# A change to a kernel

A Trainium2 kernel in raw Bass. Each change is traced through the code before it is run; then its result is given, and at the end why.

## The inputs

From the reference program:

~~~python
D_MODEL = 1024
BATCH = 1
SEQ = 256
DEPTH = 1
HEAD_DIM = 64
MIX_WIDTH = D_MODEL
RWKV_WIDTH = MIX_WIDTH // 2
MOBA_WIDTH = MIX_WIDTH - RWKV_WIDTH
RWKV_HEADS = RWKV_WIDTH // HEAD_DIM
MOBA_HEADS = MOBA_WIDTH // HEAD_DIM
DECAY_LORA = max(32, int(round(1.8 * D_MODEL ** 0.5 / 32)) * 32)
AAA_LORA = max(32, int(round(1.8 * D_MODEL ** 0.5 / 32)) * 32)
GATE_LORA = max(32, int(round(0.6 * D_MODEL ** 0.8 / 32)) * 32)
RWKV_LN_EPS = 64e-5
RWKV_PROJ = 3 * RWKV_WIDTH + DECAY_LORA + AAA_LORA + GATE_LORA
MOBA_PROJ = 3 * MOBA_WIDTH
IN_COLS = RWKV_PROJ + MOBA_PROJ
MOBA_BLOCK = 256
MOBA_TOPK = 3
MOBA_QUERY_CHUNK = 16
N_EXPERTS = 32
TOP_K = 4
D_FF = D_MODEL
SWIGLU_LIMIT = 7.0
SWIGLU_ALPHA = 1.702
EXPERT_ROWS = 128
NORM_EPS = 1e-6
N_MIXERS = 2
N_MEM = 256
MEM_HEADS = 4
MEM_HD = 64
SB_HEADS = 12
SB_HD = 64
SB_BLOCK = 128
HG_HEADS = 6
HG_DK = 128
HG_DV = 128
HG_CHUNK = 64
D_FF_2 = 4 * D_MODEL
D_MIX = SB_HEADS * SB_HD + MEM_HEADS * MEM_HD
LN_EPS = 1e-5
def setup_inputs(seed=0):
    out = dict(first_inputs(seed))
    for name, value in second_inputs(seed + 1).items():
        if name != "x":
            out[name + "_2"] = value
    return out
def setup_inputs(seed=0):
    import zlib
    import numpy as np
    out = dict(_drawn_inputs(seed))
    spreads = {}
    factors = {'norm1_g': 3.438,
     'rwkv_w_up': 8.0,
     'rwkv_k_k': 25.269,
     'rwkv_k_a': 3.539,
     'rwkv_ln_g': 18.589,
     'rwkv_ln_b': 45.591,
     'q_norm_g': 8.0,
     'k_norm_g': 8.0,
     'b_router': 30.878,
     'b_gate_up': 62.231,
     'b_down': 64.0,
     'ln_ffn_b_2': 2.782,
     'norm2_g': 4.894}
    for name, (base, spread) in spreads.items():
        noise = np.random.default_rng([zlib.crc32(name.encode()), seed]).standard_normal(out[name].shape)
        drawn = base * np.exp(spread * noise) if base else spread * noise
        out[name] = __import__('jax').numpy.asarray(drawn.astype(out[name].dtype))
    for name, factor in factors.items():
        out[name] = (out[name] * factor).astype(out[name].dtype)
    return out
~~~

## The kernel

This version passes the check below. Parts that the changes do not touch are left out, as marked.

~~~python
from contextlib import ExitStack
import math
import numpy as np
import concourse.bass as bass
from concourse import mybir
F32 = mybir.dt.float32
I32 = mybir.dt.int32
ALU = mybir.AluOpType
ACT = mybir.ActivationFunctionType
AX = mybir.AxisListType
P = 128
D = 1024
T = 256
KT = D // P
TT = T // P
# ... lines 16 to 21 left out
FF = 1024
# ... lines 23 to 29 left out
RING = 9
PRO_RING = 4
FILL = [4, 5, 6, 7, 0, 1, 8, 2, 3]
POST_SLOTS = [7, 0, 1, 8]
SLOT = 4096
UNROLL = 3
CHUNKS_E = 6
N_MOE = E_N * CHUNKS_E
TOP_K = 4
N_ITEM = E_N + (T * TOP_K - 1) // CAP + 1
N_PRO = 22
LEVELS = [1, 2, 4, 8, 16, 32, 64]
ROW = {}
_r = 0
for _name, _n in [("b_ada", 48), ("c", 8), ("norm1_g", 8), ("norm2_g", 8), ("mu", 15), ("w0", 4), ("a0", 4),
                  ("k_k", 4), ("k_a", 4), ("r_k", 4), ("ln_g", 4), ("ln_b", 4), ("qn", 1), ("kn", 1)]:
    ROW[_name] = _r
    _r += _n
N_ROWS = _r
ROW2 = {"lnm_g": N_ROWS, "lnm_b": N_ROWS + 8, "lnf_g": N_ROWS + 16, "lnf_b": N_ROWS + 24}
N_ROWS2 = 32
N_FIRST = ROW["norm2_g"]
MILESTONES = {
    "tensor": [
        "par_turned", "xss", "mod_turned", "par2_turned", "lora_w", "lora_a", "lora_g", "kkss", "bonss", "qkss", "vturned",
        "biki_turned", "shift_0", "shift_1", "wsh_spread", "logits", "ranks",
    ],
# ... lines 57 to 68 stand in the diff
    def __init__(self, eng, sem):
        self.eng, self.sem, self.n = eng, sem, 0
    def add(self, ins):
        self.n += 1
        ins.then_inc(self.sem, 1)
    def wait(self):
        self.eng.wait_ge(self.sem, self.n)
    def link(self, ins):
        self.add(ins)
        self.wait()
def build(nc, a, out):
    ctx = ExitStack()
    with ctx:
        def sb(name, shape, dt=F32):
            return ctx.enter_context(nc.sbuf_tensor(name, shape, dt))
        sems = {}
        def S(name):
            if name not in sems:
                sems[name] = ctx.enter_context(nc.semaphore(name))
            return sems[name]
        passed = {e: 0 for e in MILESTONES}
        def mark(name):
            e = next(e for e in MILESTONES if name in MILESTONES[e])
            assert MILESTONES[e][passed[e]] == name, (e, name)
            passed[e] += 1
            return S(f"{e}_milestones"), 1
        def at(name):
            e = next(e for e in MILESTONES if name in MILESTONES[e])
            return S(f"{e}_milestones"), MILESTONES[e].index(name) + 1
        ring = sb("ring", [P, RING, SLOT])
# ... lines 99 to 127 left out
        ln_st = sb("ln_st", [P, TT, 2, 6])
        ln_mv = sb("ln_mv", [P, TT, 2])
# ... lines 130 to 148 left out
        hT = ring[:, 8, 0:KT * T].rearrange("p (k t) -> p k t", k=KT)
        tok = sb("tok", [P, TT, D])
        yT = sb("yT", [P, KT, T])
        work = sb("work", [P, 6560])
        psum = ctx.enter_context(nc.psum_tensor("psum", [P, 8, 512], F32))
        def B(i):
            return psum[:, i, :]
        ws = ring[:, 4:8, :].rearrange("p a b -> p (a b)")
        def view(base, off, shape):
            n = int(np.prod(shape))
            v = base[:, off:off + n]
            if len(shape) == 1:
                return v
            names = "abcd"[:len(shape)]
            kw = {names[i]: shape[i] for i in range(len(shape))}
            return v.rearrange(f"p ({' '.join(names)}) -> p {' '.join(names)}", **kw)
        hT_f = hT[:, :, :].rearrange("p a b -> p (a b)")
        tok_f = tok[:, :, :].rearrange("p a b -> p (a b)")
        work_f = work[:, :]
# ... lines 168 to 182 left out
        praw = [view(work_f, 0, [4, T + 1]), view(work_f, 1028, [4, T + 1])]
        qk = view(work_f, 2056, [8, T])
        vm = view(work_f, 4104, [TT, RW])
        s0 = view(work_f, 5128, [RT, HD])
        bonus = view(work_f, 5384, [RT, T])
# ... lines 188 to 190 left out
        sc_p = [view(work_f, 0, [2, 3 * P]), view(ring[:, 8, :], 0, [2, 3 * P])]
        pt_p = view(work_f, 768, [2, 3 * P])
        ktr = [view(ws, 0, [8, 2 * P]), view(ws, 12032, [8, 2 * P])]
        atr = [view(ws, 2048, [8, P]), view(ws, 14080, [8, P])]
        y_inv = [view(ws, 3072, [8, HD]), view(work_f, 4096, [8, HD])]
        rr, uu = view(ws, 9984, [8, HD]), view(ws, 10496, [8, HD])
        diag = [view(work_f, 1024 * c, [8, HD]) for c in range(2)]
        off = [view(work_f, 1024 * c + 512, [8, HD]) for c in range(2)]
        bt = [view(work_f, 2048 + 512 * c, [8, HD]) for c in range(2)]
        x_inv = [view(work_f, 3072, [8, HD]), view(ws, 15104, [8, HD])]
        xt_inv = [view(work_f, 3584, [8, HD]), view(ws, 15616, [8, HD])]
        w2 = view(work_f, 4608, [8, HD])
# ... lines 203 to 207 left out
        wl = view(work_f, 2056, [3, RW])
        b_down = view(work_f, 0, [D])[0:E_N, :]
# ... lines 210 to 213 left out
        ada_last = [view(work_f, o, [512]) for o in (3072, 4736)]
        mod_acc = ([ring[:, 8, KT * T + 512 * i:KT * T + 512 * (i + 1)] for i in range(4)]
                   + [sb("mod_acc4", [P, 512])[:, :]])
        x2sq = view(work_f, 1024, [KT, T])
        shift_d = view(work_f, 5384, [KT, P])
        act = view(work_f, 2048, [4, 2, CAP])
        act_tm = view(work_f, 2560, [512])
        xe = view(work_f, 3072, [4, 2, CAP])
        ended = yT[0:1, 2:8, :].rearrange("p a b -> p (a b)").rearrange("p (g e) -> p g e", g=N_ITEM)
        x_tm = yT[:, 0:2, :].rearrange("p a b -> p (a b)")
        ye = view(work_f, 3584, [512])
        sel = view(work_f, 4096, [TT, CAP])
        selw = view(work_f, 4224, [TT, 2, CAP])
        selT = view(work_f, 4480, [T])
        gt = view(work_f, 4736, [512])
        ut = view(work_f, 5248, [512])
        sgm = view(work_f, 5760, [512])
        one_e = view(work_f, 6272, [CAP])
        bgu = sb("bgu", [P, 512])[:, :]
        mem_tok = view(ws, 9984, [TT, D])
        memT = view(tok_f, 0, [KT, T])
        ws2 = ring[:, 3:7, :].rearrange("p a b -> p (a b)")
        sbq = view(ws2, 0, [6, T])
        sbk = view(ws2, 1536, [6, T])
        sbv = view(ws2, 3072, [TT, SB_W])
        qm = view(ws2, 4608, [2, T])
        ms = view(ws2, 5120, [4, T])
        mpt = view(ws2, 6144, [4, T])
        ee = [view(ws2, 7168 + 1024 * i, [2, 512]) for i in range(2)]
        sp = [view(ws2, 9216 + 1024 * i, [2, 512]) for i in range(2)]
        ln_rows = [view(ws2, 11264 + 1024 * j, [D]) for j in range(4)]
# ... lines 245 to 250 stand in the diff
        def by_four(v):
            return v.rearrange("p (c q) -> p q c", c=4)
        def chunk_cols(w, c0, n):
            return w[:, c0:c0 + n].rearrange("(k p) n -> p k n", p=P)
        W_IN = [(1536, LORA), (512, 512), (0, 512), (1024, 512), (1824, 512), (2336, 512), (2848, 512)]
        MOBA_SMALL = [16, 52]
        PRO = ([("ada", i) for i in range(4)] + [("in", 0), ("in", 1)]
               + [v for i in range(5) for v in (("ada", 4 + i), ("in", 2 + i))]
               + [("mem", 0), ("ada", 9), ("out", 0), ("out", 1), ("ada", 10), ("ada", 11)])
        assert len(PRO) == N_PRO
        def pos(kind, i):
            return PRO.index((kind, i))
        def on_dve(n):
            return PRO[n][0] == "ada" and 4 <= PRO[n][1] < 9
        def halves_before(n):
            return 2 * sum(not on_dve(x) for x in range(n))
        def ada_rows(s):
            return ring[:, s, :].rearrange("p (k n) -> p k n", k=2)
        def pro_slot(n):
            return (n + 2) % PRO_RING
        def slot8(s, n=512):
            return ring[:, s, 0:KT * n].rearrange("p (k n) -> p k n", k=KT)
        def moe_slot(m):
            return FILL[m % RING]
        W_SB = [[(2304, T), (0, T)], [(768, 512)], [(256, 512)], [(1280, 512)], [(1792, 512)]]
        N_POST = len(W_SB) + 2 + 8 + 8
        def moe_loads(s):
            return sum(moe_slot(m) == s for m in range(N_MOE))
        def post_slot(n):
            return POST_SLOTS[n % 4]
        def post_count(n):
            return sum(len(W_SB[x]) if x < len(W_SB) else 1 for x in range(n % 4, n + 1, 4))
        block = ctx.enter_context(nc.Block())
        @block.sync
        def _(sp_):
# ... lines 286 to 292 left out
            load(tok[:, :, :], a["x"][0].rearrange("(i p) d -> p i d", p=P), S("x_in"))
            for n in range(N_PRO):
# ... lines 295 to 305 left out
                elif kind == "in":
                    c0, w = W_IN[i]
                    load(slot8(s, w), chunk_cols(a["w_in"][0], c0, w), S(f"pro_in{s}"))
# ... lines 309 to 322 left out
            def moe_src(e, j):
                if j < 4:
                    h, c0 = j // 2, 2 * (j % 2)
                    return a["w_gate_up"][0, e, 512 * h:512 * (h + 1), :].rearrange(
                        "(p c) n -> p c n", c=4)[:, c0:c0 + 2, :]
                return a["w_down"][0, e, 512 * (j - 4):512 * (j - 3), :].rearrange("(p c) n -> p c n", c=4)
            def moe_src_dyn(e, j):
                if j < 4:
                    h, c0 = j // 2, 2 * (j % 2)
                    return a["w_gate_up"][0, bass.ds(e, 1), 512 * h:512 * (h + 1), :].rearrange(
                        "o (p c) n -> p (o c) n", c=4)[:, c0:c0 + 2, :]
                return a["w_down"][0, bass.ds(e, 1), 512 * (j - 4):512 * (j - 3), :].rearrange(
                    "o (p c) n -> p (o c) n", c=4)
            def moe_dst(m):
                s, j = moe_slot(m), m % CHUNKS_E
                return ring[:, s, :].rearrange("p (k n) -> p k n", k=2 if j < 4 else 4)
            for m in range(RING):
# ... lines 340 to 346 left out
                load(moe_dst(m), moe_src(m // CHUNKS_E, m % CHUNKS_E), S(f"moe_in{moe_slot(m)}"))
# ... lines 348 to 357 left out
            with sp_.Fori(0, full) as i:
                for c in range(step):
# ... lines 360 to 363 left out
                    load(moe_dst(m), moe_src_dyn(i * UNROLL + m // CHUNKS_E, m % CHUNKS_E),
                         S(f"moe_in{moe_slot(m)}"))
            for c in range(full * step, N_MOE - RING):
# ... lines 367 to 370 left out
                load(moe_dst(m), moe_src(m // CHUNKS_E, m % CHUNKS_E), S(f"moe_in{moe_slot(m)}"))
            g_early = last_of(E_N - 2)
            g = last_of(E_N - 1)
            for n in range(N_POST):
                s = post_slot(n)
# ... lines 376 to 385 left out
                else:
                    sp_.wait_ge(S("down_used"), 2 * (n - 18))
                if n < 5:
                    c = 0
                    for c0, w in W_SB[n]:
                        load(slot8(s)[:, :, c:c + w], chunk_cols(a["w_in_sb_2"][0], c0, w), S(f"moe_in{s}"))
                        c += w
                elif n < 7:
                    load(slot8(s), chunk_cols(a["w_out_2"][0], 512 * (n - 5), 512), S(f"moe_in{s}"))
                elif n < 15:
                    load(slot8(s), chunk_cols(a["w_up_2"][0], 512 * (n - 7), 512), S(f"moe_in{s}"))
                else:
                    r0 = 512 * (n - 15)
                    load(ring[:, s, :].rearrange("p (k n) -> p k n", k=4),
                         a["w_down_2"][0, r0:r0 + 512, :].rearrange("(k p) n -> p k n", p=P), S(f"moe_in{s}"))
            for i in range(TT):
                for h in range(2):
                    sp_.wait_ge(S("out_ready"), 2 * i + h + 1)
                    nc.sync.dma_start(out[0, i * P:(i + 1) * P, 512 * h:512 * (h + 1)],
                                      tok[:, i, 512 * h:512 * (h + 1)]).then_inc(S("out_stored"), 16)
            sp_.wait_ge(S("out_stored"), 16 * 4)
        @block.gpsimd
        def _(g):
# ... lines 409 to 430 left out
            ch.wait()
# ... lines 432 to 456 left out
            ch.wait()
# ... lines 458 to 464 left out
            ch.wait()
# ... lines 466 to 489 left out
        def _(pe):
# ... lines 491 to 497 left out
            for b in range(4):
                for k in (2 * b, 2 * b + 1):
                    for i in range(TT):
                        last = tr(bank2(4 + b)[:, k % 2, i * P:(i + 1) * P], tok[:, i, k * P:(k + 1) * P])
# ... lines 502 to 533 left out
            def mod_sum(x, bank, c0):
                pe.wait_ge(S("mod_acc"), x - 3)
                for j in range(4):
                    last = mm(B(bank)[:, c0 + j:c0 + j + 1], mod_acc[x - 4][:, j * P:(j + 1) * P], ones[:, 0:1],
                              start=True, stop=True)
                last.then_inc(S("mod_sum"), 1)
            def proj(n, job):
# ... lines 541 to 543 left out
                for half in range(2):
                    if job >= 4:
                        pe.wait_ge(S("proj_copied"), job - 3)
                    bank = 1 + job % 4
                    if job == 1:
                        pe.wait_ge(S("memT_ready"), 4)
                    for jj in range(2):
                        j = 2 * half + jj
# ... lines 552 to 554 left out
                        for k in range(KT):
                            last = mm(bank2(bank)[0:m, jj, :], w[:, k, j * P:j * P + m], hT[:, k, :],
                                      start=k == 0, stop=k == KT - 1)
                    last.then_inc(S("halves_used"), 1)
                    job += 1
                return job
            pe.wait_ge(*at("h_ready"))
            pe.wait_ge(S("h_ready_d"), 1)
            job = 0
            for n in (4, 5, 6):
                job = proj(n, job)
# ... lines 566 to 578 left out
            job = proj(7, job)
# ... lines 580 to 592 left out
            for n in (8, 9):
                if n == 8:
                    pe.wait_ge(*at("g_copied"))
                job = proj(n, job)
            def vm_rows(half, ks):
                for k in ks:
                    last = mm(B([1, 4][half]), hT[:, k, half * P:(half + 1) * P], slot8(pro_slot(pos("in", 6)))[:, k, :],
                              start=k == 0, stop=k == KT - 1)
                return last
            def qk_spread(pair, bank):
                for jj in range(2):
                    mm(bank2(bank)[:, jj, :], bc16[0:16, 4 * pair + 2 * jj:4 * pair + 2 * jj + 2, :].rearrange(
# ... lines 605 to 725 left out
            def wkv_keys(c, half):
                for q, par_, m, p0 in heads:
                    if m // 2 == half:
# ... lines 729 to 856 left out
            def w_out_part(n, half, ks):
                for jj in range(2):
                    j = 2 * half + jj
                    for k in ks:
                        last = mm(bank2(4 + 2 * (n - 18) + half)[:, jj, :], slot8(pro_slot(pos("out", n - 18)))[:, k, j * P:(j + 1) * P],
                                  yT[:, k, :], start=k == 4 and jj == 0, stop=k == 3, skip_group_check=True)
# ... lines 863 to 896 left out
            pe.wait_ge(*at("shift_out"))
# ... lines 898 to 916 left out
            def gather(g):
                pe.wait_ge(S("e_sel"), g)
                for ti in range(TT):
                    for h in range(2):
                        last = mm(B(0)[CAP * h:CAP * (h + 1), :], sel[:, ti, :],
                                  tok[:, ti, 512 * h:512 * (h + 1)], start=ti == 0, stop=ti == TT - 1)
# ... lines 923 to 952 left out
            def expert(pieces, landed, passes):
                slots = [moe_slot(m) for m in pieces]
                n = pe.value_load(passes, min_val=1, max_val=T // CAP)
                with pe.Fori(0, n):
# ... lines 957 to 966 left out
                    def gate_up(k, u):
                        w = ring[:, slots[k // 2], :].rearrange("p (k n) -> p k n", k=2)
                        for h in range(2):
                            c0 = FF * u + 512 * h
                            ins = mm(B(1 + u)[CAP * h:CAP * (h + 1), :], xe[:, k % 4, k // 4, :],
                                     w[:, k % 2, c0:c0 + 512], start=False, stop=k == KT - 1)
# ... lines 973 to 1000 left out
                    for k in range(KT):
                        if k % 4 == 0:
                            landed(4 + k // 4)
                        w = ring[:, slots[4 + k // 4], :].rearrange("p (k n) -> p k n", k=4)
# ... lines 1005 to 1011 left out
            with pe.Fori(0, rounds) as i:
                for j in range(UNROLL):
                    pieces = range(CHUNKS_E * j, CHUNKS_E * (j + 1))
                    def landed(c):
                        m = pieces[c]
                        pe.wait_ge(S(f"moe_in{moe_slot(m)}"), i * (16 * per_round) + 16 * (m // RING + 1))
                    expert(pieces, landed, npass[0:1, bass.ds(i * UNROLL + j, 1)])
            for e in range(rounds * UNROLL, E_N):
                pieces = range(CHUNKS_E * e, CHUNKS_E * (e + 1))
                def landed(c):
                    pe.wait_ge(S(f"moe_in{moe_slot(pieces[c])}"), 16 * (pieces[c] // RING + 1))
# ... lines 1023 to 1027 left out
            def arrived2(n):
                pe.wait_ge(S(f"moe_in{post_slot(n)}"), 16 * (moe_loads(post_slot(n)) + post_count(n)))
            def post_w(n):
                return slot8(post_slot(n))
# ... lines 1032 to 1037 left out
            def lin_rows(j, n, c0):
                b = job_bank(j)
                arrived2(n)
                for jj in range(2):
                    for k in range(KT):
                        if j == 0 and jj == 0:
                            pe.wait_ge(S("x3"), k + 1)
                        last = mm(bank2(b)[:, jj, :], post_w(n)[:, k, c0 + jj * P:c0 + (jj + 1) * P], xT[:, k, :],
# ... lines 1046 to 1102 left out
            for b in range(4):
                for jj in range(2):
                    for i in range(TT):
                        k = 2 * b + jj
                        last = tr(B(2 + b)[:, (i * 2 + jj) * P:(i * 2 + jj + 1) * P], xT[:, k, i * P:(i + 1) * P])
# ... lines 1108 to 1143 left out
            arrived2(4)
# ... lines 1145 to 1163 left out
            for i in range(TT):
                for h in range(2):
                    if i == 0:
                        arrived2(5 + h)
# ... lines 1168 to 1174 left out
                    if i == 1 and h == 0:
                        pe.wait_ge(S("ln_xn"), 2)
                        for k in range(KT):
                            last = tr(B(k // 4)[:, (k % 4) * P:(k % 4 + 1) * P], tok[:, 0, k * P:(k + 1) * P])
                        last.then_inc(S("ln_turned"), 1)
            def up_first(job, i):
                for jj in range(2):
                    for k in range(KT):
                        if job == 0 and jj == 0 and i == 1:
                            pe.wait_ge(S("x4_d" if k & 2 else "x4_a"), k // 4 * 2 + k % 2 + 1)
                        c0 = (2 * job + jj) * P
                        last = mm(bank2(job)[:, jj, i * P:(i + 1) * P], post_w(7)[:, k, c0:c0 + P],
                                  xT[:, k, i * P:(i + 1) * P], start=k == 0, stop=k == KT - 1)
                return last
            arrived2(7)
            pe.wait_ge(S("x4_first"), 1)
            up_first(0, 0)
            for k in range(KT):
                if k % 4 == 0:
                    pe.wait_ge(S("ln_xn"), 3 + k // 4)
                last = tr(B(2 + k // 2)[:, (k % 2) * P:(k % 2 + 1) * P], tok[:, 1, k * P:(k + 1) * P])
                if k % 2 == 1:
                    last.then_inc(S("ln_turned"), 1)
            up_first(1, 0)
            for job in range(2):
                up_first(job, 1).then_inc(S("up_done"), 1)
            job = 2
            for n in range(8, 15):
                arrived2(n)
                w = post_w(n)
                for half in range(2):
                    if job >= 4:
                        pe.wait_ge(S("up_read"), job - 3)
                    b = job % 4
                    for jj in range(2):
                        for k in range(KT):
                            c0 = (2 * half + jj) * P
                            last = mm(bank2(b)[:, jj, :], w[:, k, c0:c0 + P], xT[:, k, :],
# ... lines 1213 to 1241 stand in the diff
            A = nc.scalar.activation
            def dma(dst, src, sem):
                nc.scalar.dma_start(dst, src).then_inc(sem, 16)
            def rows(name):
                v = a[name]
                v = v[0] if len(v.shape) == 2 else v[0].rearrange("a b -> (a b)")
                return v.rearrange("(r c) -> r c", c=P)
            n_dma = 0
            for name, key in [("c", "c"), ("b_ada", "b_ada"), ("norm1_g", "norm1_g")]:
                src = rows(key)
                dma(prow[ROW[name]:ROW[name] + src.shape[0], :], src, S("par_first_in"))
            ac.wait_ge(S("pool_stage"), 1)
            for name, key in [("norm2_g", "norm2_g"),
                              ("w0", "rwkv_w0"), ("a0", "rwkv_a0"), ("k_k", "rwkv_k_k"), ("k_a", "rwkv_k_a"),
                              ("r_k", "rwkv_r_k"), ("ln_g", "rwkv_ln_g"), ("ln_b", "rwkv_ln_b")]:
                src = rows(key)
                dma(prow3[ROW[name] - N_FIRST:ROW[name] - N_FIRST + src.shape[0], :], src, S("par_in"))
                n_dma += 1
            mu = a["rwkv_mu"]
            r0 = ROW["mu"] - N_FIRST
            dma(prow3[r0:r0 + 14, :], mu[0, 0:14 * P].rearrange("(r c) -> r c", c=P), S("par_in"))
            dma(prow3[r0 + 14:r0 + 15, 0:32], mu[:, 14 * P:14 * P + 32], S("par_in"))
            n_dma += 2
            for name, key in [("qn", "q_norm_g"), ("kn", "k_norm_g")]:
                for c0 in (0, HD):
                    dma(prow3[ROW[name] - N_FIRST:ROW[name] - N_FIRST + 1, c0:c0 + HD], a[key], S("par_in"))
# ... lines 1268 to 1273 left out
            ch.link(A(par[:, 0:N_FIRST], B(1)[:, 0:N_FIRST], ACT.Copy))
            A(sigc[:, :], par[:, ROW["c"]:ROW["c"] + KT], ACT.Sigmoid).then_inc(*mark("sigc_ready"))
            for n, b in enumerate((4, 6)):
                ac.wait_ge(S("x_turned"), b - 3)
                A(xT[:, 2 * (b - 4):2 * (b - 4) + 2, :], bank2(b), ACT.Copy).then_inc(S("xcopy_a"), 1)
# ... lines 1279 to 1283 left out
            A(ada_sb, B(0), ACT.Copy).then_inc(S("ada_copied"), 1)
            ac.wait_ge(*at("par2_turned"))
            A(par[:, N_FIRST:N_ROWS + N_ROWS2], B(1)[:, N_FIRST:N_ROWS + N_ROWS2], ACT.Copy)
# ... lines 1287 to 1291 left out
            job = 0
            def proj_copies(dsts):
                nonlocal job
                for dst in dsts:
                    ac.wait_ge(S("halves_used"), 2 * 4 + job + 1)
                    b = 1 + job % 4
                    if dst.shape[0] < P:
                        last = A(dst, B(b)[0:dst.shape[0], 0:T], ACT.Copy)
                    elif len(dst.shape) == 3:
                        last = A(dst, bank2(b), ACT.Copy)
                    else:
                        last = A(dst, B(b), ACT.Copy)
                    last.then_inc(S("proj_copied"), 1)
                    job += 1
# ... lines 1306 to 1328 left out
            for j in range(2):
                last = A(gT[:, 2 * j:2 * j + 2, :], bank2(5 + j), ACT.Copy)
# ... lines 1331 to 1335 left out
            for j in range(4):
                ac.wait_ge(S("halves_used"), 2 * 4 + job + 1)
                A(qk[:, 2 * j:2 * j + 2, :], bank2(1 + job % 4), ACT.Copy)
                A(yT[:, 2 * j:2 * j + 2, :], bank2(1 + job % 4), ACT.Square).then_inc(S("proj_copied"), 1)
                job += 1
# ... lines 1341 to 1353 left out
            A(vm[:, 0, :], B(1), ACT.Copy).then_inc(S("proj_copied"), 1)
            def rwkv_tokens():
                ac.wait_ge(S("halves_used"), 2 * 10 + 2)
                A(vm[:, 1, :], B(4), ACT.Copy).then_inc(S("proj_copied"), 1)
                ac.wait_ge(*at("vturned"))
                A(vtok[:, 0, :], B(5), ACT.Copy)
                A(vtok[:, 1, :], B(6), ACT.Copy).then_inc(*mark("vtok_ready"))
                ac.wait_ge(*at("biki_turned"))
                A(bitok, B(3), ACT.Copy, scale=-1.0)
                A(kitok, B(4), ACT.Copy).then_inc(*mark("biki_tok"))
            def ada_copy(x, bank):
                ac.wait_ge(S("halves_used"), halves_before(pos("ada", x)) + 2)
                A(ada_last[x % 2] if x >= 10 else ada_late, B(bank), ACT.Copy).then_inc(S("ada_copied"), 1)
            def moba_exp(i):
                ac.wait_ge(S("moba_m"), i + 1)
                o = MOBA_SMALL[i % 2]
                for par_ in range(2):
                    for ti in range(TT):
                        v = sc_p[i % 2][:, par_, 0:P] if ti == 0 else sc_p[i % 2][:, par_, P:3 * P]
                        c0 = o + ti * 2 + par_
                        last = A(v, v, ACT.Exp, bias=small[:, c0:c0 + 1], scale=ATT_SCALE,
                                 accum_out=small[:, c0 + 4:c0 + 5])
# ... lines 1376 to 1379 left out
            for i in range(RT):
                ac.wait_ge(S("moba_t"), i + 1)
                A(pt_p[:, 0, :], B(3)[:, 0:3 * P], ACT.Copy)
                A(pt_p[:, 1, :], B(4)[:, 0:3 * P], ACT.Copy).then_inc(S("moba_tc"), 1)
# ... lines 1384 to 1386 left out
                A(yT[:, 4 + i, :], B(5)[:, 0:T], ACT.Copy).then_inc(S("moba_oc"), 1)
                if i % 2:
                    ac.wait_ge(S("halves_used"), 2 * 11 + i // 2 + 1)
                    A((km, vmem)[i // 2][:, :, :], bank2(6), ACT.Copy).then_inc(S("mem_kv"), 1)
            def q8(v, n=8):
                return v.rearrange("p (q t) -> p q t", q=n)
            for c in range(TT):
                ac.wait_ge(S("kk_scores"), c + 1)
                for par_ in range(2):
                    last = A(diag[c][:, 4 * par_:4 * par_ + 4, :], q8(B([0, 6][c] + par_)[:, 0:T], 4), ACT.Copy)
                last.then_inc(S("kk_out"), 1)
                for par_ in range(2):
                    last = A(off[c][0:HD, 4 * par_:4 * par_ + 4, :], q8(B([0, 6][c] + par_)[0:HD, T:2 * T], 4), ACT.Copy)
                last.then_inc(S("kk_out"), 1)
            lv = [(4, 5, 6), (0, 1, 7)]
            for l in range(1, 6):
                for c in range(TT):
# ... lines 1404 to 1406 left out
                    A(y_inv[c], q8(B(lv[c][0])), ACT.Copy).then_inc(S(f"y_copied{c}"), 1)
# ... lines 1408 to 1414 left out
            for c in range(TT):
                ac.wait_ge(S("r_done"), c + 1)
                A(rr[:, 0:4, :], q8(B(2)[:, 0:T], 4), ACT.Copy).then_inc(S("rr_a"), 1)
# ... lines 1418 to 1420 left out
                A(uu, q8(B(0)), ACT.Copy).then_inc(S("w_copied"), 1)
# ... lines 1422 to 1424 left out
                A(w2[HD:P, :, :], q8(B(1)[HD:P, :]), ACT.Copy).then_inc(S("w_copied"), 1)
                ac.wait_ge(S("yo_done"), c + 1)
                A(yT[:, 0:RT, c * P:(c + 1) * P], q8(B(4), RT), ACT.Copy).then_inc(S("yo_copied"), 1)
# ... lines 1428 to 1431 left out
            for h in range(2):
                ac.wait_ge(*at(f"shift_{h}"))
                A(tok[:, 0, 512 * h:512 * (h + 1)], B(h), ACT.Copy)
                last = A(tok[:, 1, 512 * h:512 * (h + 1)], B(h), ACT.Copy)
            last.then_inc(*mark("shift_out"))
# ... lines 1437 to 1449 left out
            last.then_inc(*mark("prob_e"))
            ada_copy(10, 6)
            ada_copy(11, 7)
            def x_out(g):
                ac.wait_ge(S("e_gather"), g)
                A(by_four(x_tm), B(0).rearrange("p (q c) -> p q c", c=4), ACT.Copy).then_inc(S("e_xtm"), 1)
            def xe_out(g):
                ac.wait_ge(S("e_xturn"), g)
                A(xe.rearrange("p c h s -> p (c h s)"), B(0), ACT.Copy).then_inc(S("e_xe"), 1)
# ... lines 1459 to 1464 left out
            with ac.Fori(0, total) as g:
# ... lines 1466 to 1469 left out
                A(act.rearrange("p c h s -> p (c h s)"), B(3), ACT.Copy).then_inc(S("e_actT"), 1)
                xe_out(g + 2)
                ac.wait_ge(S("e_down"), g * 2 + 2)
                A(ye, B(3), ACT.Copy).then_inc(S("e_ye"), 1)
# ... lines 1474 to 1479 left out
            def lin_a(j, dst, scale):
                ac.wait_ge(S("lin_done"), j + 1)
                A(dst, bank2(j % 2), ACT.Copy, scale=scale).then_inc(S("lin_a"), 1)
# ... lines 1483 to 1501 left out
            def mem_turned_out(i):
                ac.wait_ge(S("mem_t"), i + 1)
                A(mpt.rearrange("p (a b) t -> p a (b t)", a=2), psum[:, 6:8, :], ACT.Copy).then_inc(S("mem_tc"), 1)
            def mem_values_out(i):
                ac.wait_ge(S("mem_o"), i + 1)
                A(yT[:, 6 + i, :], B(6)[:, 0:T], ACT.Copy).then_inc(S("mem_oc"), 1)
# ... lines 1508 to 1510 left out
            for b in range(2):
                ac.wait_ge(S("x3_turned"), b + 1)
                A(x3t[:, :, 2 * b * P:(2 * b + 2) * P], B(2 + b).rearrange("p (i x) -> p i x", i=2), ACT.Copy,
# ... lines 1514 to 1530 left out
            stay(5)
            mem_values_out(1)
            weights(5)
            ch.link(A(small[:, 9:10], small[:, 0:1], ACT.Sqrt))
            for i in range(0, 6, 2):
                ac.wait_ge(S("sb_o"), i + 1)
                A(yT[:, i, :], B([0, 1, 6, 7, 2, 3][i])[:, 0:T], ACT.Copy).then_inc(S("sb_oc_a"), 1)
            def ln_root(n):
                ac.wait_ge(S("ln_stat"), n + 1)
                i = n % TT
                A(ln_r[:, i:i + 1], ln_mv[:, i, 1:2], ACT.Sqrt, bias=small[:, 2:3]).then_inc(S("ln_root"), 1)
            def x4_out(k, i):
                g0, b0 = ROW2["lnm_g"] + k, ROW2["lnm_b"] + k
                src = B(k // 4)[:, (k % 4) * P:(k % 4 + 1) * P] if i == 0 else B(2 + k // 2)[:, (k % 2) * P:(k % 2 + 1) * P]
                return A(xT[:, k, i * P:(i + 1) * P], src, ACT.Identity,
                         bias=par[:, b0:b0 + 1], scale=par[:, g0:g0 + 1])
            ln_root(0)
            ac.wait_ge(S("ln_turned"), 1)
            for k in range(KT):
                last = x4_out(k, 0)
            last.then_inc(S("x4_first"), 1)
            ln_root(1)
            for k in (0, 1, 4, 5):
                ac.wait_ge(S("ln_turned"), 2 + k // 2)
                x4_out(k, 1).then_inc(S("x4_a"), 1)
            for job in range(16):
                ac.wait_ge(S("up_done"), job + 1)
# ... lines 1558 to 1563 stand in the diff
        def _(ve):
            ch = Chain(ve, S("dve_chain"))
            V = nc.vector
            def col(name, m, n=1):
                r = (ROW if name in ROW else ROW2)[name]
                return par[:, r + m:r + m + n]
            ch.add(V.memset(small[:, 0:1], 1e-6))
            ch.add(V.memset(small[:, 1:2], 64e-5))
            ch.add(V.memset(small[:, 2:3], 1e-5))
            V.memset(small[:, 3:64], 0.0).then_inc(*mark("eps_ready"))
            for n, b in enumerate((5, 7)):
                ve.wait_ge(S("x_turned"), b - 3)
                V.tensor_copy(xT[:, 2 * (b - 4):2 * (b - 4) + 2, :], bank2(b)).then_inc(S("xcopy_d"), 1)
            ve.wait_ge(S("xcopy_d"), 2)
            V.tensor_tensor(hT[:, 2:4, :], xT[:, 2:4, :], xT[:, 2:4, :], ALU.mult)
            V.tensor_tensor(hT[:, 6:8, :], xT[:, 6:8, :], xT[:, 6:8, :], ALU.mult).then_inc(*mark("xsq_d"))
            ve.wait_ge(*at("sigc_ready"))
            V.tensor_tensor(silc, col("c", 0, KT).unsqueeze(2).broadcast_to([P, KT, 32]),
                            sigc[:, :].unsqueeze(2).broadcast_to([P, KT, 32]), ALU.mult)\
                .then_inc(*mark("silc_ready"))
            ve.wait_ge(S("rs_ready"), 1)
            ch.link(V.reciprocal(rstd[:, :], rstd[:, :]))
            ve.wait_ge(S("xcopy_a"), 2)
            rb = rstd[:, :].unsqueeze(1).broadcast_to([P, KT, T])
            V.tensor_tensor(hT[:, :, :], xT[:, :, :], rb, ALU.mult).then_inc(S("xn_ready"), 1)
            def ada_sum(n, bank):
# ... lines 1590 to 1606 left out
            def mix_chunk(pr, dst, mu0, widths, copied):
# ... lines 1608 to 1612 left out
                ch.add(V.tensor_tensor(k2[:, 0:full, :], pr[:, 0:full, 0:T], pr[:, 0:full, 1:T + 1], ALU.subtract))
                if full < n:
                    w = widths[-1]
                    ch.add(V.tensor_tensor(k2[0:w, full, :], pr[0:w, full, 0:T], pr[0:w, full, 1:T + 1],
                                           ALU.subtract))
                ch.wait()
                for j, w in enumerate(widths):
                    last = V.scalar_tensor_tensor(out=dst[0:w, j, :], in0=k2[0:w, j, :],
                                                  scalar=par[0:w, ROW["mu"] + mu0 + j:ROW["mu"] + mu0 + j + 1],
                                                  in1=pr[0:w, j, 1:T + 1], op0=ALU.mult, op1=ALU.add)
# ... lines 1623 to 1651 left out
            ch.wait()
            qf = q_cum.rearrange("p m (c t) -> p (m c) t", c=TT)
            ch.link(V.tensor_copy(qmid[:, :], qf[:, :, 63]))
            ch.link(V.tensor_tensor(qf, qf, qmid[:, :].unsqueeze(2).broadcast_to([P, RT * TT, P]), ALU.subtract))
            V.tensor_tensor(sg, q_cum, sg, ALU.subtract).then_inc(*mark("q_ready"))
# ... lines 1657 to 1665 left out
            for m in range(RT):
                ch.add(V.tensor_scalar(k2[:, m, :], aT[:, m, :], 1.0, col("k_a", m), ALU.subtract, ALU.mult))
            ch.wait()
# ... lines 1669 to 1696 left out
            def moba_max(i):
# ... lines 1698 to 1705 left out
                ch.wait()
                ch.add(V.tensor_reduce(small[:, o + 8:o + 10], sc[:, :, 0:P], AX.X, ALU.max))
                ch.add(V.tensor_reduce(small[:, o + 10:o + 12], sc[:, :, P:3 * P], AX.X, ALU.max))
                ch.wait()
# ... lines 1710 to 1741 left out
            for c in range(TT):
# ... lines 1743 to 1749 left out
                ch.wait()
# ... lines 1751 to 1757 left out
            for l in range(1, 6):
                for c in range(TT):
                    ve.wait_ge(S(f"xtp{c}"), l)
                    if l < 5:
                        ve.wait_ge(S(f"xp{c}"), l)
                        V.tensor_tensor(x_inv[c], x_inv[c], q8(B(lv[c][2])), ALU.subtract).then_inc(S(f"x_ready{c}"), 1)
                    V.tensor_tensor(xt_inv[c], xt_inv[c], q8(B(lv[c][1])), ALU.subtract).then_inc(S(f"xt_ready{c}"), 1)
# ... lines 1765 to 1772 left out
            for c in range(TT):
# ... lines 1774 to 1777 left out
                if c == 0:
# ... lines 1779 to 1783 left out
                    ch.wait()
# ... lines 1785 to 1789 left out
                V.tensor_tensor(uu[HD:P, :, :], uu[HD:P, :, :], q8(B(5)[HD:P, :]), ALU.subtract)\
# ... lines 1791 to 1809 left out
            w_sh = view(work_f, 1024, [KT, E_N])
# ... lines 1811 to 1815 left out
            for b in range(4):
# ... lines 1817 to 1820 left out
                for jj in range(2):
                    k = 2 * b + jj
                    last = V.scalar_tensor_tensor(out=xT[:, k, :], in0=bank2(4 + b)[:, jj, :],
# ... lines 1824 to 1831 left out
            ch.wait()
            for i in range(TT):
                ch.add(V.max(top8[:, i, :], logit[:, i, :]))
            ch.wait()
# ... lines 1836 to 1839 left out
            ch.wait()
# ... lines 1841 to 1843 left out
            ch.wait()
# ... lines 1845 to 1847 left out
            ch.wait()
            ch.link(V.tensor_tensor(selm[:, :, :], selm[:, :, :], posm[:, :, :], ALU.mult))
            V.tensor_tensor(selm[:, :, :], selm[:, :, :], wt[:, :, :], ALU.add).then_inc(*mark("sel_mask"))
            for i in range(TT):
                for h in range(2):
                    v = tok[:, i, 512 * h:512 * (h + 1)]
# ... lines 1854 to 1876 left out
            ve.wait_ge(*at("prob_e"))
# ... lines 1878 to 1886 left out
            ch.wait()
# ... lines 1888 to 1907 left out
            ch.link(V.tensor_tensor(item_p[:, :], iota[0:1, 0:N_ITEM], item_f[:, :], ALU.subtract))
# ... lines 1909 to 1970 left out
            for b in range(2, 4):
                ve.wait_ge(S("x3_turned"), b + 1)
                V.tensor_scalar(x3t[:, :, 2 * b * P:(2 * b + 2) * P], B(2 + b).rearrange("p (i x) -> p i x", i=2),
# ... lines 1974 to 1996 left out
            def half(v, h):
                return v[:, 512 * h:512 * (h + 1)]
            def ln_stats(i, h):
                z = half(tok[:, i, :], h)
                ch.link(V.tensor_tensor(z, B(4 + 2 * i + h), half(x3t[:, i, :], h), ALU.add))
                ch.link(V.bn_stats(ln_st[:, i, h, :], z))
                if h:
                    V.bn_aggr(ln_mv[:, i, :], ln_st[:, i, :, :].rearrange("p a b -> p (a b)")).then_inc(S("ln_stat"), 1)
            def ln_inverse(n):
                i = n % TT
                ve.wait_ge(S("ln_stat"), n + 1)
                ve.wait_ge(S("ln_root"), n + 1)
                ch.link(V.reciprocal(ln_r[:, i:i + 1], ln_r[:, i:i + 1]))
            ve.wait_ge(S("x3t_a"), 2)
            ve.wait_ge(S("x3t_d"), 2)
            for i in range(TT):
                for h in range(2):
                    ve.wait_ge(S("mix_done"), 2 * i + h + 1)
                    ln_stats(i, h)
                ln_inverse(i)
                for h in range(2):
                    V.tensor_scalar(half(tok[:, i, :], h), half(tok[:, i, :], h), ln_mv[:, i, 0:1], ln_r[:, i:i + 1],
                                    ALU.subtract, ALU.mult).then_inc(S("ln_xn"), 1)
            for k in (2, 3, 6, 7):
                ve.wait_ge(S("ln_turned"), 2 + k // 2)
                V.tensor_scalar(xT[:, k, P:T], B(2 + k // 2)[:, (k % 2) * P:(k % 2 + 1) * P], col("lnm_g", k),
                                col("lnm_b", k), ALU.mult, ALU.add).then_inc(S("x4_d"), 1)
            ve.wait_ge(S("ln_xn"), 4)
            ve.wait_ge(S("ln_rows_in"), 16 * 4)
            for i in range(TT):
                ch.add(V.scalar_tensor_tensor(out=x3t[:, i, :], in0=tok[:, i, :], scalar=ALPHA, in1=ln_rows[0],
                                              op0=ALU.mult, op1=ALU.mult))
            ch.wait()
# ... lines 2030 to 2044 stand in the diff
                    ch.link(V.scalar_tensor_tensor(out=z, in0=z, scalar=ln_mv[:, i, 0:1], in1=half(ln_rows[2], h),
# ... lines 2046 to 2051 stand in the diff
    import concourse.bacc as bacc
    from concourse.bass_utils import run_bass_kernel_spmd
    nc = bacc.Bacc("TRN2", target_bir_lowering=False, num_devices=1, dynamic_dma_scratch_size=1024)
    arrays, aps = {}, {}
    for name, value in inputs.items():
        if name in _UNUSED:
            continue
        v = np.ascontiguousarray(value)
        arrays["in_" + name] = v
        aps[name] = nc.dram_tensor("in_" + name, v.shape, F32, kind="ExternalInput").ap()
    out = nc.dram_tensor("out_0", (1, T, D), F32, kind="ExternalOutput").ap()
    build(nc, aps, out)
    r = run_bass_kernel_spmd(nc, [arrays], core_ids=[0])
    return r.results[0]["out_0"]
~~~

## The check

Each version is built for the chip and then run in the instruction-level simulator with its race detector on. The run must end, and the outputs must be finite and agree with the reference within bounds. A version can fail by a data race, a semaphore race, a deadlock, NaN or inf, wrong values, a read of memory that it has not written, or a refusal by the build. The simulator fills memory that was never written with NaN and refuses most reads of bytes that still belong to an earlier tile.

## Change 1, to the kernel above

~~~diff
--- before.py
+++ after.py
@@ -57,12 +57,14 @@
     "scalar": [
         "sigc_ready", "h_ready", "tanh_ready", "gate_sig", "sg_ready", "a_ready", "kksq",
         "g_copied", "kk_norm", "decays", "fac_ready", "qk_rs", "vtok_ready", "biki_tok",
-        "shift_out", "prob_e",
+        "shift_out", "prob_e", "p1_copied",
     ],
     "vector": [
         "eps_ready", "xsq_d", "silc_ready", "mods_ready", "kk_raw", "q_ready", "fac_arg",
         "kk_ready", "rk_ready", "biki_ready", "qk_inv", "bonus_ready", "cen_ready", "y_ready",
         "shift_ready", "wsh_ready", "zeroed", "lbias_out", "neg_max", "sel_mask", "wt_ready", "npass_ready",
+        "hid_s0", "hid_s1", "hid_s2", "hid_s3", "hid_s4", "hid_s5", "down_t0", "hid_s6", "down_t1", "hid_s7",
+        "down_t2", "down_t3", "down_t4", "down_t5", "down_t6", "down_t7",
     ],
 }
 class Chain:
@@ -245,6 +247,15 @@
         hid = view(ws2, 0, [32, T])
         fr = view(ws2, 8192, [2, 2, T])
         dd = [view(work_f, 1024 * i, [2, 512]) for i in range(6)]
+        hid_p = hid.rearrange("p (q a) t -> p q a t", a=2)
+        s2m, s3m, s4m = [view(work_f, 2048 * j, [16, P]) for j in range(3)]
+        spare = ring[:, 2, :]
+        t_odd = [view(ws2, c0, [2, 512]) for c0 in (9216, 10240, 15360)]
+        t_even = [view(spare, 1024 * j, [2, 512]) for j in range(3)]
+        wino = [t_even, t_odd]
+        p1_out = view(ws2, 8192, [512])
+        u2, u4 = view(spare, 3072, [512]), view(spare, 3584, [512])
+        P_BANK = {1: 4, 6: 5, 5: 6, 2: 7, 3: 0, 7: 1, 4: 2}
         x3t = tok[:, :, :]
         def bank2(i):
             return B(i).rearrange("p (a b) -> p a b", a=2)
@@ -1213,29 +1224,37 @@
                                       start=k == 0, stop=k == KT - 1)
                     last.then_inc(S("up_done"), 1)
                     job += 1
-            def down_piece(n):
-                return ring[:, post_slot(n), :].rearrange("p (k n) -> p k n", k=4)
-            for n in range(15, 21):
-                arrived2(n)
-                for kk_ in range(4):
-                    k = 4 * (n - 15) + kk_
-                    pe.wait_ge(S("up_read"), k // 2 + 1)
-                    for i in range(TT):
-                        for h in range(2):
-                            last = mm(B(4 + 2 * i + h), hid[:, k, i * P:(i + 1) * P],
-                                      down_piece(n)[:, kk_, 512 * h:512 * (h + 1)], start=k == 0, stop=False)
-                    if kk_ % 2:
-                        last.then_inc(S("down_used"), 1)
+            def down_piece(t):
+                return ring[:, post_slot(15 + t), :].rearrange("p (q a h n) -> p q a h n", q=2, a=2, h=2)
+            def down_product(q, pr):
+                t, jj = q // 2, q % 2
+                w, (t1, t2, t4) = down_piece(t), wino[t % 2]
+                x, y = {1: (hid_p[:, q, 0, 0:P], w[:, jj, 0, 0, :]),
+                        2: (hid_p[:, q, 1, 0:P], w[:, jj, 1, 0, :]),
+                        3: (s4m[:, q, :], w[:, jj, 1, 1, :]),
+                        4: (hid_p[:, q, 1, P:T], t4[:, jj, :]),
+                        5: (hid_p[:, q, 0, P:T], t1[:, jj, :]),
+                        6: (s2m[:, q, :], t2[:, jj, :]),
+                        7: (s3m[:, q, :], w[:, jj, 0, 1, :])}[pr]
+                return mm(B(P_BANK[pr]), x, y, start=q == 0, stop=q == 15)
+            for t in range(6):
+                arrived2(15 + t)
+                pe.wait_ge(*at(f"down_t{t}"))
+                pe.wait_ge(*at(f"hid_s{t}"))
+                for q in (2 * t, 2 * t + 1):
+                    for pr in P_BANK:
+                        if q == 0 and pr in (3, 7, 4):
+                            pe.wait_ge(S("up_relu"), {3: 13, 7: 14, 4: 15}[pr])
+                        last = down_product(q, pr)
+                    last.then_inc(S("down_used"), 1)
             arrived2(21)
             arrived2(22)
-            pe.wait_ge(S("up_read"), 16)
-            for i in range(TT):
-                for h in range(2):
-                    for k in range(24, 32):
-                        last = mm(B(4 + 2 * i + h), hid[:, k, i * P:(i + 1) * P],
-                                  down_piece(15 + k // 4)[:, k % 4, 512 * h:512 * (h + 1)],
-                                  start=False, stop=k == 31)
-                    last.then_inc(S("down_done"), 1)
+            pe.wait_ge(*at("down_t7"))
+            pe.wait_ge(*at("hid_s7"))
+            for pr in P_BANK:
+                for q in range(12, 16):
+                    last = down_product(q, pr)
+                last.then_inc(S("down_done"), 1)
         @block.scalar
         def _(ac):
             ch = Chain(ac, S("act_chain"))
@@ -1558,6 +1577,9 @@
                 if job >= 2:
                     ac.wait_ge(S("up_read"), job - 1)
                 A(fr[:, job % 2, :, :], bank2(job % 4), ACT.Relu).then_inc(S("up_relu"), 1)
+            ac.wait_ge(S("up_read"), 16)
+            ac.wait_ge(S("down_done"), 1)
+            A(p1_out, B(P_BANK[1]), ACT.Copy).then_inc(*mark("p1_copied"))
             ln_root(2)
             ln_root(3)
         @block.vector
@@ -2030,15 +2052,50 @@
             for i in range(TT):
                 ch.add(V.scalar_tensor_tensor(out=x3t[:, i, :], in0=ln_rows[1], scalar=ALPHA, in1=x3t[:, i, :],
                                               op0=ALU.mult, op1=ALU.add))
+            def hidden_sums(t):
+                qs = slice(2 * t, 2 * t + 2)
+                a11, a12 = hid_p[:, qs, 0, 0:P], hid_p[:, qs, 1, 0:P]
+                a21, a22 = hid_p[:, qs, 0, P:T], hid_p[:, qs, 1, P:T]
+                ve.wait_ge(S("up_read"), 2 * t + 2)
+                ch.link(V.tensor_tensor(s3m[:, qs, :], a11, a21, ALU.subtract))
+                V.tensor_tensor(a21, a21, a22, ALU.add)
+                ch.link(V.tensor_tensor(s2m[:, qs, :], a22, s3m[:, qs, :], ALU.subtract))
+                V.tensor_tensor(s4m[:, qs, :], a12, s2m[:, qs, :], ALU.subtract).then_inc(*mark(f"hid_s{t}"))
+            def weight_sums(t):
+                n = 15 + t
+                w = ring[:, post_slot(n), :].rearrange("p (q a h n) -> p q a h n", q=2, a=2, h=2)
+                b11, b12, b21, b22 = w[:, :, 0, 0, :], w[:, :, 0, 1, :], w[:, :, 1, 0, :], w[:, :, 1, 1, :]
+                t1, t2, t4 = wino[t % 2]
+                ve.wait_ge(S(f"moe_in{post_slot(n)}"), 16 * (moe_loads(post_slot(n)) + post_count(n)))
+                if t >= 2:
+                    ve.wait_ge(S("down_used"), 2 * (t - 1))
+                ch.link(V.tensor_tensor(t1, b12, b11, ALU.subtract))
+                V.tensor_tensor(b12, b22, b12, ALU.subtract)
+                ch.link(V.tensor_tensor(t2, b22, t1, ALU.subtract))
+                V.tensor_tensor(t4, b21, t2, ALU.subtract).then_inc(*mark(f"down_t{t}"))
             for job in range(16):
                 ve.wait_ge(S("up_relu"), job + 1)
                 V.tensor_tensor(hid[:, 2 * job:2 * job + 2, :], fr[:, job % 2, :, :], fr[:, job % 2, :, :], ALU.mult)\
                     .then_inc(S("up_read"), 1)
+                if job % 2:
+                    hidden_sums(job // 2)
+                if job == 12:
+                    weight_sums(0)
+                if job == 14:
+                    weight_sums(1)
+            for t in range(2, 8):
+                weight_sums(t)
             ch.wait()
-            for i in range(TT):
-                for h in range(2):
-                    ve.wait_ge(S("down_done"), 2 * i + h + 1)
-                    ln_stats(i, h)
+            def add_product(n, pr, i, h):
+                z = half(x3t[:, i, :], h)
+                ve.wait_ge(S("down_done"), n)
+                return V.tensor_tensor(z, B(P_BANK[pr]), z, ALU.add)
+            def down_stats(n, pr, i, h, whole):
+                ch.link(add_product(n, pr, i, h))
+                ch.link(V.bn_stats(ln_st[:, i, h, :], half(tok[:, i, :], h)))
+                if whole:
+                    V.bn_aggr(ln_mv[:, i, :], ln_st[:, i, :, :].rearrange("p a b -> p (a b)")).then_inc(S("ln_stat"), 1)
+            def down_out(i):
                 ln_inverse(TT + i)
                 for h in range(2):
                     z = half(tok[:, i, :], h)
@@ -2046,6 +2103,23 @@
                                                    op0=ALU.subtract, op1=ALU.mult))
                     V.scalar_tensor_tensor(out=z, in0=z, scalar=ln_r[:, i:i + 1], in1=half(ln_rows[3], h),
                                            op0=ALU.mult, op1=ALU.add).then_inc(S("out_ready"), 1)
+            ch.link(add_product(1, 1, 0, 0))
+            ve.wait_ge(*at("p1_copied"))
+            ve.wait_ge(S("down_done"), 2)
+            ch.link(V.tensor_tensor(u2, B(P_BANK[6]), p1_out, ALU.add))
+            ch.add(V.tensor_tensor(half(x3t[:, 1, :], 0), half(x3t[:, 1, :], 0), u2, ALU.add))
+            ve.wait_ge(S("down_done"), 3)
+            ch.link(V.tensor_tensor(u4, B(P_BANK[5]), u2, ALU.add))
+            for i in range(TT):
+                ch.add(V.tensor_tensor(half(x3t[:, i, :], 1), half(x3t[:, i, :], 1), u4, ALU.add))
+            ch.wait()
+            down_stats(4, 2, 0, 0, False)
+            down_stats(5, 3, 0, 1, True)
+            down_out(0)
+            down_stats(6, 7, 1, 1, False)
+            ch.link(add_product(6, 7, 1, 0))
+            down_stats(7, 4, 1, 0, True)
+            down_out(1)
 N_PAR_DMA = 8 + 2 + 4 + 4
 _UNUSED = ("w_in_hg_2", "lower_bounds_2", "hg_norm_g_2")
 def kernel(**inputs):
~~~

### Trace

1. The hunks in order.
- MILESTONES: scalar gains p1_copied; vector gains hid_s0..7 and down_t0..7, interleaved.
- Views: hid_p over hid; s2m, s3m, s4m in work_f 0:6144; t_odd in ws2 at 9216, 10240, 15360; t_even, u2, u4 in ring slot 2; p1_out at ws2 8192:8704; P_BANK uses banks 4,5,6,7,0,1,2.
- PE: the down projection becomes seven Winograd products over q = 0..15, with waits on down_t, hid_s, up_relu; down_used rises once per q in the first PE loop (q = 0..11), down_done 7 times.
- ScalarE: copy of bank 4 into p1_out after up_read 16 and down_done 1.
- VectorE: hidden_sums, weight_sums (one op in place on the ring slot), add_product, down_stats, down_out.
- VectorE tail: u2, u4, accumulation into x3t, statistics, output.

2. Does the mark order match the list? The loop gives hid_s0 (job 1), s1, s2, s3, s4, s5 (job 11), down_t0 (job 12), hid_s6 (13), down_t1 (14), hid_s7 (15), then down_t2..7. This equals the list, so the assert in mark holds. p1_copied is last on ScalarE.

3. The algebra. T1 = b12−b11, T3 = b22−b12 (in place), T2 = b22−T1, t4 = b21−T2. S3 = a11−a21, S1 = a21+a22 (in place), S2 = a22−S3 = S1−a11, S4 = a12−S2. Products: P1 = a11·b11, P2 = a12·b21, P3 = S4·b22, P4 = a22·t4, P5 = S1·T1, P6 = S2·T2, P7 = S3·T3. With U2 = P1+P6 and U4 = U2+P5: C11 = P1+P2, C12 = U4+P3, C21 = U2+P7+P4 (the sign sits in t4), C22 = U4+P7. The tail adds P1, P2 to (0,0); u4, P3 to (0,1); u2, P7, P4 to (1,0); u4, P7 to (1,1). All four match. Index k = 4t+2jj+a in the slot and 2q+a in hid agree with q = 2t+jj. The down_done numbers follow P_BANK order 1,6,5,2,3,7,4 → 1..7, and the calls (1,1), 2 for P6, 3 for P5, (4,2), (5,3), (6,7), (7,4) agree. All in fp32.

4. In-place hazards on VectorE. In hidden_sums the s3m op reads a21 and is linked, so it completes before `a21, a21, a22` writes. That add carries no increment; its neighbour reads a22 and s3m only, and a22 is not written. PE reads S1 after hid_s{t}, an increment on a later VectorE op; the Trainium skill, "PSUM — Partial Sum Buffer", states that the VectorE queue is strict FIFO, and the linked s2m op lies between. weight_sums has the same shape: t1 linked, b12 overwritten, t2 linked, t4 marked. The read of hid after the squaring is closed by `ve.wait_ge(S("up_read"), 2 * t + 2)`; for t = 0 at job 1 that is 2, for t = 7 it is 16.

5. Buffer reuse of wino. weight_sums(t) for t ≥ 2 waits down_used ≥ 2(t−1), meaning pieces 0..t−2 done; t−2 is the last user of the same set. t = 2: 2; t = 7: 12, which the first PE loop reaches after t = 5. Pieces 6 and 7 use t_even and t_odd, separate sets. Correct.

6. Deadlock? PE finishes all up jobs before the down loop, with waits up_read ≥ job−3. weight_sums(0) after job 12 needs post load 15 in slot POST_SLOTS[3] = 8, last holding load 11 (up jobs 8, 9). weight_sums(1) after job 14 needs load 16 in slot 7, last holding load 12 (jobs 10, 11). The sync waits for n = 15..18 are in lines 376 to 385, left out. If load 15 waits for its slot's readers, up_done 10, PE reaches that with up_read ≥ 6 only; PE's job 15 needs up_read 12, reached before weight_sums(0) blocks, so every up job completes regardless. ScalarE job 14 needs up_read 13, raised before the block. Later loads wait `down_used ≥ 2*(n−18)`: n = 19 needs 2, n = 22 needs 8; two increments per piece remain, and PE piece t needs only load 15+t. weight_sums(4) needs load 19, which needs piece 0. No cycle.

7. Reload of a slot that VectorE now writes and reads. Load 19 into slot 8 follows down_used 2, which follows PE's wait on down_t0, which follows all of weight_sums(0). Ordered through that chain.

8. PSUM banks. Banks 0, 1, 2 were last read by Relu jobs 12, 13, 14; PE waits up_relu 13, 14, 15 before products 3, 7, 4 at q = 0. Matches. Banks 4..7 were last read in ln_stats, earlier on VectorE than hid_s0. Each product owns a bank, start only at q = 0, output 512 fp32 wide. The interleaving of groups is across banks only.

9. Bank 4 has two new readers: ScalarE `A(p1_out, B(P_BANK[1]), ACT.Copy)` after down_done 1, and VectorE `ch.link(add_product(1, 1, 0, 0))` after `down_done ≥ 1`. Is one ordered after the other? VectorE waits `at("p1_copied")` only on the next line, after its read of bank 4. ScalarE waits up_read 16, raised by VectorE at job 15, long before. Nothing from VectorE's add reaches ScalarE before the copy. Both engines are released by the same increment, down_done = 1, and both read all 128 partitions × 512 columns of bank 4. VectorE by then has finished weight_sums(7), since PE waited down_t7, and sits at that wait; ScalarE sits at it too. The Trainium skill, "PSUM — Partial Sum Buffer", states that two engines on one bank × quadrant collide, a ScalarE read with a VectorE read included, with an error and wrong read data. This is a bank conflict, on essentially every schedule.

10. Remaining SBUF aliases. p1_out overlays fr; the copy waits up_read 16, after the last squaring reads fr. t_odd 9216:11264 sits between fr and ln_rows (11264:15360), and 15360:16384 ends exactly at ws2's end; it overlays sp, used in attention before mix_done, which VectorE passed. Slot 2 is outside POST_SLOTS and ws2 (slots 3..6); its last MoE load was consumed by PE earlier. s2m..s4m overlay dd in work_f, attention scratch whose users are left out. u2, u4 fill 3072:4096, apart from t_even. Each is written before it is read. Every tensor_tensor has at most one PSUM input.

11. Tail ordering on x3t. The initial x3t adds are drained by `ch.wait()` before the tail. The add of u2 is drained by the following link; the u4 adds by `ch.wait()`. down_stats(6,7,1,1) writes ln_st[:,1,1], (7,4,1,0) writes ln_st[:,1,0] and aggregates; ln_stat becomes 3 then 4, matching ln_root(2), ln_root(3). PE's writes to banks 5, 6, 7, 0, 1, 2 end before the matching down_done. out_ready still counts 4.

12. Weighing. Algebra, marks, counts and slot reuse close. The one open fault is step 9: unordered ScalarE and VectorE reads of PSUM bank 4, released by one increment. The forecast is a failure as a PSUM bank conflict, with some chance that the detector treats read against read as harmless and the version passes.

Verdict before the run: it fails with a data race (chance of passing: 33 in 100).

### Result

The version failed with a data race.

~~~text
PsumBankConflict: PSUM bank conflict (core 0): Activation READ(psum) and the earlier DVE READ(psum) both use PSUM bank 4, partitions 0-31, and nothing orders them: the earlier instruction is DVE instruction #751 and engine Activation is only synchronized with DVE instructions through #750.
Prior Instruction I-4938 : DVE TensorTensor wait:S[down_done]>=1 out=[dt.float32@tok_set:[[2048, 128], [1, 512]]] in=[dt.float32@psum_set+2048:[[4096, 128], [1, 512]], dt.float32@tok_set:[[2048, 128], [1, 512]]] op=AluOpType.add  update:S[dve_chain]++1
Current Instruction I-4059 : ACT Activation wait:S[down_done]>=1 out=[dt.float32@ring_set+20480:[[36864, 128], [1, 512]]] in=[dt.float32@psum_set+2048:[[4096, 128], [1, 512]], 0, 1, 0] func=ActivationFunctionType.Copy  update:S[scalar_milestones]++1
~~~

## Trying a fix

Step 9 found this. The Activation READ, waiting `down_done` >= 1 and writing `ring_set+20480`, is the copy into `p1_out`; DVE #751 is `add_product(1, 1, 0, 0)`. Both read bank 4. The printed `p1_copied` wait can order them if it stands before the add.

~~~diff
--- before.py
+++ after.py
@@ -2104,6 +2104,6 @@
                     V.scalar_tensor_tensor(out=z, in0=z, scalar=ln_r[:, i:i + 1], in1=half(ln_rows[3], h),
                                            op0=ALU.mult, op1=ALU.add).then_inc(S("out_ready"), 1)
+            ve.wait_ge(*at("p1_copied"))
             ch.link(add_product(1, 1, 0, 0))
-            ve.wait_ge(*at("p1_copied"))
             ve.wait_ge(S("down_done"), 2)
             ch.link(V.tensor_tensor(u2, B(P_BANK[6]), p1_out, ALU.add))
~~~

VectorE now reads bank 4 only after the ScalarE copy has completed. That copy needs `up_read` 16 and `down_done` 1, neither of which depends on the moved add, so no cycle arises and no count changes. Banks 5, 6, 7, 0, 1 and 2 have only VectorE readers in the tail. The remaining risk is a later fault that the stop at bank 4 hid, in the tail sums or the numerical bounds. Chance of passing: 88 in 100.

The patched version passed the check.

The run confirms that the `p1_copied` wait orders the two reads of bank 4 and that no further fault stops the check; the patched version was not run on a chip. The patch cures the fault and keeps all seven products. It gives up only the overlap of those two reads, which was the conflict. The reverse order, with the ScalarE copy waiting for an increment on VectorE's add, is another place to mend.

## Why change 1 failed

The rule comes from the Trainium skill, "PSUM — Partial Sum Buffer": two engines may not access one bank × 32-partition quadrant at once, reads against reads included. Before the change, VectorE alone read the down projection's banks, in `ln_stats`, so `down_done` was enough.

A chip could be harmed too (not run): the page reports an error status and mostly wrong read data when such reads overlap.

The trace in hindsight. The forecast of a failure was right, and step 9 decided it. One sentence of step 8 is false: banks 4 and 5 were not last read in `ln_stats`. After their reads there, `tr(B(2 + k // 2)...)` writes them again, and they are read for `xT` by ScalarE in `x4_out` (bank 4) and by VectorE's `tensor_scalar` (bank 5). TensorE waits for those reads through `x4_a` and `x4_d` in `up_first`, so step 8's conclusion stands. The result settles step 12's doubt: the detector does count a read against a read on one bank. Step 6 reasoned conditionally about left-out sync waits for loads 15 to 18. Step 10 rested on left-out lines for the users of `dd` and `sp` and on a guess about slot 2's last load. The patched version differs only in the moved wait, so those places raised nothing in the simulator.

To carry over. When a change gives one PSUM bank a second reader on another engine, in the same 32-partition quadrant, check that one read is ordered after the completion of the other, directly or through a chain of waits. A shared wait on the TensorE producer alone leaves the two reads unordered, and reads collide as writes do.
